# A change to a kernel

A Trainium2 kernel in Tile for eight cores. Each change is traced through the code before it is run; then its result is given, and at the end why.

## The inputs

From the reference program:

~~~python
D_MODEL = 1024
BATCH = 1
SEQ = 128
DEPTH = 1
DEC_BATCH = 1
DEC_SEQ = 256
PAST_LEN = 128
GRID_W = 64
FOURIER_WIDTH = D_MODEL
N_FOURIER_GROUPS = 8
FOURIER_GROUP_DIM = FOURIER_WIDTH // N_FOURIER_GROUPS
N_RET_HEADS = D_MODEL // 256
RET_HEAD_DIM = 128
RET_WIDTH = N_RET_HEADS * RET_HEAD_DIM
CHUNK = 128
IN_WIDTH = FOURIER_WIDTH + 4 * RET_WIDTH + 2 * D_MODEL
N_EXPERTS = 64
N_EXPERT_GROUPS = 8
TOPK_GROUPS = 4
TOP_K = 8
EXPERT_DIM = 256
SHARED_DIM = 256
ROUTED_SCALE = 2.5
ROPE_BASE = 10000.0
EPS = 1e-6
kernel_name = 'hybrid_fnet_retention_moe_diffusion_step'
_drawn_inputs = setup_float32
def setup_float32(seed: int = 0) -> dict:
    key = jax.random.key(0)
    ks = jax.random.split(key, 32)
    f32 = jnp.float32
    n = lambda i, shape, s: jax.random.normal(ks[i], shape, f32) * s
    gam = 1.0 - 2.0 ** (-5.0 - jnp.arange(N_RET_HEADS, dtype=f32))
    decay0 = jnp.log(gam) - jnp.log1p(-gam)
    st_shape = (DEC_BATCH, DEPTH, N_RET_HEADS, RET_HEAD_DIM, RET_HEAD_DIM)
    return {
        'x_prompt': n(0, (BATCH, SEQ, D_MODEL), 1.0),
        'x_sample': n(1, (DEC_BATCH, DEC_SEQ, D_MODEL), 1.0),
        'state_ret_fwd': n(2, st_shape, 0.5),
        'state_ret_bwd': n(3, st_shape, 0.5),
        'c': n(4, (DEC_BATCH, D_MODEL), 1.0),
        'c_ctx': n(5, (D_MODEL,), 1.0),
        'w_ada': n(6, (DEPTH, D_MODEL, 6 * D_MODEL), 0.5 * D_MODEL ** -0.5),
        'b_ada': n(7, (DEPTH, 6 * D_MODEL), 0.02),
        'norm1_g': 1.0 + n(8, (DEPTH, D_MODEL), 0.01),
        'norm2_g': 1.0 + n(9, (DEPTH, D_MODEL), 0.01),
        'w_in': n(10, (DEPTH, D_MODEL, IN_WIDTH), D_MODEL ** -0.5),
        'ret_decay_fwd': decay0[None] + n(11, (DEPTH, N_RET_HEADS), 0.01),
        'ret_decay_bwd': decay0[None] + n(12, (DEPTH, N_RET_HEADS), 0.01),
        'ret_gn_g': 1.0 + n(13, (DEPTH, RET_WIDTH), 0.01),
        'w_four_out': n(14, (DEPTH, FOURIER_WIDTH, D_MODEL), FOURIER_WIDTH ** -0.5),
        'w_ret_out': n(15, (DEPTH, RET_WIDTH, D_MODEL), RET_WIDTH ** -0.5),
        'w_out': n(16, (DEPTH, D_MODEL, D_MODEL), D_MODEL ** -0.5),
        'w_router': n(17, (DEPTH, D_MODEL, N_EXPERTS), D_MODEL ** -0.5),
        'router_bias': n(18, (DEPTH, N_EXPERTS), 0.01),
        'w_exp_gate': n(19, (DEPTH, N_EXPERTS, D_MODEL, EXPERT_DIM), D_MODEL ** -0.5),
        'w_exp_up': n(20, (DEPTH, N_EXPERTS, D_MODEL, EXPERT_DIM), D_MODEL ** -0.5),
        'w_exp_down': n(21, (DEPTH, N_EXPERTS, EXPERT_DIM, D_MODEL), EXPERT_DIM ** -0.5),
        'w_shared_gate': n(22, (DEPTH, D_MODEL, SHARED_DIM), D_MODEL ** -0.5),
        'w_shared_up': n(23, (DEPTH, D_MODEL, SHARED_DIM), D_MODEL ** -0.5),
        'w_shared_down': n(24, (DEPTH, SHARED_DIM, D_MODEL), SHARED_DIM ** -0.5),
        'final_norm_g': 1.0 + n(25, (D_MODEL,), 0.01),
    }
def setup_float32(seed=0):
    import zlib
    import numpy as np
    out = dict(_drawn_inputs(seed))
    spreads = {}
    factors = {'state_ret_fwd': 5.785,
     'state_ret_bwd': 4.86,
     'norm1_g': 5.297,
     'norm2_g': 3.075,
     'ret_gn_g': 6.639,
     'final_norm_g': 5.604}
    for name, (base, spread) in spreads.items():
        noise = np.random.default_rng([zlib.crc32(name.encode()), seed]).standard_normal(out[name].shape)
        drawn = base * np.exp(spread * noise) if base else spread * noise
        out[name] = __import__('jax').numpy.asarray(drawn.astype(out[name].dtype))
    for name, factor in factors.items():
        out[name] = (out[name] * factor).astype(out[name].dtype)
    return out
def setup_inputs():
    return {k: jnp.asarray(v).astype(jnp.bfloat16) for k, v in setup_float32(0).items()}
~~~

## The kernel

This version passes the check below. Parts that the changes do not touch are left out, as marked.

~~~python
import numpy as np
import ml_dtypes
from concourse import mybir, bass
BF = mybir.dt.bfloat16
F32 = mybir.dt.float32
F32R = mybir.dt.float32r
AF = mybir.ActivationFunctionType
ALU = mybir.AluOpType
AX = mybir.AxisListType
PE8 = ("core_a", "core_b", "hbm")
PE4 = ("core_a", "core_b")
EPS = 1e-6
# ... lines 13 to 25 left out
def _tables():
    nf = 32
    inv = 10000.0 ** (-np.arange(nf, dtype=np.float64) / nf)
    r = np.repeat(np.arange(4), 64).astype(np.float64)
# ... lines 30 to 43 left out
    ident = np.eye(128)
# ... lines 45 to 48 left out
    bf = np.ascontiguousarray(np.concatenate([_bf(ident), _bf(rot.T), _bf(center), hi, lo, _bf(np.triu(np.ones((128, 128))))], 1))
    f32 = np.ascontiguousarray(np.concatenate([cosT, sinT], 1).astype(np.float32))
    return bf, f32
def kernel(tc, ins, outs):
    nc = tc.nc
    G8 = [list(range(8))]
    V, S, T, P = nc.vector, nc.scalar, nc.tensor, nc.gpsimd
    pid = nc.partition_id()
    hid_ = pid // 2
    bft, f32t = _tables()
    bft_d = nc.inline_tensor(bft, name="bf_consts")
    f32_d = nc.inline_tensor(f32t, name="f32_consts")
# ... lines 61 to 70 stand in the diff
    vec2 = tile([16, 128], BF, "vec2")
    nc.scalar.dma_start(out=vec2[0:8, :], in_=ins["c"][0].rearrange("(a b) -> a b", b=128))
    nc.scalar.dma_start(out=vec2[8:16, :], in_=ins["c_ctx"].rearrange("(a b) -> a b", b=128))
    x_sb = p1.tile([128, 3, 1024], BF, name="x_sb", tag="x_sb")
    nc.scalar.dma_start(out=x_sb[:, 0:2, :], in_=ins["x_sample"][0].rearrange("(t p) d -> p t d", p=128))
    nc.scalar.dma_start(out=x_sb[:, 2, :], in_=ins["x_prompt"][0])
    wada = ins["w_ada"][0].rearrange("(k p) n -> p k n", p=128)
    wa1 = sb.tile([128, 8, 256], BF, name="wa1", tag="wsd")
    nc.sync.dma_start(out=wa1[:], in_=wada[:, :, bass.ds(pid * 256, 256)])
    cb = tile([128, bft.shape[1]], BF, "cb")
    idi = tile([128, 128], F32, "idi")
    P.iota(idi[:], [[1, 128]], base=0, channel_multiplier=-1, allow_small_or_imprecise_dtypes=True)
    ident_t = tile([128, 128], BF, "ident")
    V.tensor_scalar(ident_t[:], idi[:], 0.0, None, ALU.is_equal)
# ... lines 85 to 101 stand in the diff
    s0 = tile([128, 2, 128], BF, "s0")
    xo = tile([48, 1024], BF, "xo")
    wa2 = sb.tile([128, 8, 512], BF, name="wa2", tag="wsg")
    wfo = tile([128, 8, 1024], BF, "wfo")
    wro = tile([128, 4, 1024], BF, "wro")
    wout = tile([128, 8, 1024], BF, "wout")
# ... lines 108 to 113 stand in the diff
        load_qkvg(2)
        nc.sync.dma_start(out=cf[:], in_=f32_d[:, :])
        nc.sync.dma_start(out=s0[:, 0, :], in_=ins["state_ret_fwd"][0, 0, 0])
        nc.sync.dma_start(out=s0[:, 1, :], in_=ins["state_ret_bwd"][0, 0, 0])
        load_qkvg(3)
        nc.sync.dma_start(out=win[:, :, 640:896], in_=wi[:, :, bass.ds(3072 + pid * 256, 256)])
        nc.sync.dma_start(out=wa2[:], in_=wada[:, :, bass.ds(2048 + pid * 512, 512)])
        nc.sync.dma_start(out=xo[0:32, :], in_=ins["x_sample"][0][bass.ds(pid * 32, 32), :])
        nc.sync.dma_start(out=xo[32:48, :], in_=ins["x_prompt"][0][bass.ds(pid * 16, 16), :])
        nc.sync.dma_start(out=wfo[:], in_=ins["w_four_out"][0].rearrange("(k p) n -> p k n", p=128))
        nc.sync.dma_start(out=wro[:], in_=ins["w_ret_out"][0].rearrange("(k p) n -> p k n", p=128))
        nc.sync.dma_start(out=wout[:], in_=ins["w_out"][0].rearrange("(k p) n -> p k n", p=128))
        nc.sync.dma_start(out=wrt[:], in_=ins["w_router"][0].rearrange("(k p) n -> p k n", p=128))
        nc.sync.dma_start(out=rbias[:], in_=ins["router_bias"][:, :].broadcast_to([48, 64]))
# ... lines 128 to 132 left out
    def load_expert(e):
        g, d = weg[e], wed[e]
        nc.sync.dma_start(out=g[:, :, 0:256], in_=ins["w_exp_gate"][0, e].rearrange("(k p) n -> p k n", p=128))
        nc.sync.dma_start(out=g[:, :, 256:512], in_=ins["w_exp_up"][0, e].rearrange("(k p) n -> p k n", p=128))
        nc.sync.dma_start(out=d[:], in_=ins["w_exp_down"][0, e].rearrange("(k p) n -> p k n", p=128))
    def hold(e):
        for t_ in (weg[e][0:1, 0, 0:1], weg[e][0:1, 0, 256:257], wed[e][0:1, 0, 0:1]):
            P.memset(t_, 0.0)
    NPRE = 2
    alloc_experts(sb, range(NPRE))
    o = 0
    def nxt(n):
        nonlocal o
        r = cb[:, o:o + n]
# ... lines 147 to 150 left out
    for _ in range(2):
        cdsd, msd, c2a, ms2a = nxt(256), nxt(128), nxt(256), nxt(256)
        TB.append(dict(cdsd=cdsd, cd=cdsd[:, 0:128], msd=msd, ce=c2a[:, 0:256:2], co=c2a[:, 1:256:2], se=ms2a[:, 0:256:2], so=ms2a[:, 1:256:2]))
    tri = nxt(128)
    cosT, sinT = cf[:, 0:256], cf[:, 256:512]
    def const(val, dt, name):
        t = tile([128, 128], dt, name)
        V.memset(t[:].bitcast(F32) if dt == F32R else t[:], val)
        return t
    onesf = const(1.0, F32, "onesf")
    ones128 = const(1.0 / 128, F32R, "ones128")
    onesd = const(1.0 / 1024, F32R, "onesd")
    def split(hi, lo, src):
        S.copy(hi, src)
# ... lines 165 to 197 stand in the diff
                    T.matmul(mp[:, j], wt[:, k, j * 128:(j + 1) * 128], scTk[:, k], start=(k == 0), stop=(k == 7))
            mlo = tile([128, nt, 2], F32, name + "lo")
# ... lines 200 to 251 stand in the diff
        P.iota(ei[:], [[-128, 2], [1, 256]], base=0, channel_multiplier=-1, allow_small_or_imprecise_dtypes=True)
        darg = tile([128, 512], F32, "darg")
        emx = tile([128, 512], F32, "emx")
        V.tensor_scalar(darg[:], ei[:], 0.0, lg[:, 0:1], ALU.max, ALU.mult)
        V.tensor_scalar(emx[:], ei[:], 0.0, lg[:, 1:2], ALU.min, ALU.mult)
        V.tensor_sub(darg[:], darg[:], emx[:])
        DT = tile([128, 512], F32, "DT")
        S.activation(DT[:], darg[:], AF.Exp, bias=lnq[:, 0:1])
        iq = tile([128, 512], F32, "iq")
        P.iota(iq[:, 0:256], [[1, 256]], base=1, channel_multiplier=0, allow_small_or_imprecise_dtypes=True)
        P.iota(iq[:, 256:512], [[-1, 256]], base=256, channel_multiplier=0, allow_small_or_imprecise_dtypes=True)
        ik = tile([128, 2], F32, "ik")
        P.iota(ik[:, 0:1], [[0, 1]], base=127, channel_multiplier=-1, allow_small_or_imprecise_dtypes=True)
        P.iota(ik[:, 1:2], [[0, 1]], base=0, channel_multiplier=1, allow_small_or_imprecise_dtypes=True)
        qw = tile([128, 2, 256], F32, "qw")
        kw = tile([128, 2], F32, "kw")
        for j in range(2):
            S.activation(qw[:, j, :], iq[:, j * 256:(j + 1) * 256], AF.Exp, bias=lnq[:, 0:1], scale=lg[:, j:j + 1])
            S.activation(kw[:, j:j + 1], ik[:, j:j + 1], AF.Exp, scale=lg[:, j:j + 1])
        modT = tile([128, 48, 2], F32, "modT")
        V.tensor_tensor(modT[:, 0:16, :], m1a, vT[:, 0:16].unsqueeze(2).broadcast_to([128, 16, 2]), ALU.add)
        A1 = tile([128, 8, 2], F32, "A1")
        V.scalar_tensor_tensor(A1[:], modT[:, 8:16, :], 1.0, vT[:, 48:56].unsqueeze(2).broadcast_to([128, 8, 2]), ALU.add, ALU.mult)
        hTh = tile([128, 8, 384], BF, "hTh")
        hTl = tile([128, 8, 384], BF, "hTl")
        hT = (hTh, hTl)
# ... lines 278 to 294 stand in the diff
            pps = [new() for _ in cols]
            if cols == [None]:
                for t in range(3):
                    for d in range(8):
                        for h in range(2):
                            T.matmul(pps[0][:, t * 128:(t + 1) * 128], hT[h][:, d, t * 128:(t + 1) * 128], win[:, d, 256:384], start=(d == 0 and h == 0), stop=(d == 7 and h == 1))
                return pps
            for d in range(8):
                for pp, col in zip(pps, cols):
                    for h in range(2):
                        T.matmul(pp[:], win[:, d, col:col + 128], hT[h][:, d, :], start=(d == 0 and h == 0), stop=(d == 7 and h == 1))
            return pps
# ... lines 307 to 311 left out
        uh = tile([128, 384], BF, "uh")
        ul = tile([128, 384], BF, "ul")
        split(uh[:], ul[:], pu[:])
        def tb(n):
            return (TB[0][n], TB[1][n])
        fh = lateb[:].rearrange("p a b -> p (a b)")[:, 3072:3840].rearrange("p (t c) -> p t c", t=3)
        fl = lateb[:].rearrange("p a b -> p (a b)")[:, 3840:4608].rearrange("p (t c) -> p t c", t=3)
        fps = []
        for t in range(3):
            fvp = new(256)
            mm3(fvp[:], (uh[:, t * 128:(t + 1) * 128], ul[:, t * 128:(t + 1) * 128]), tb("cdsd"))
            fps.append(fvp)
        fsb = late(0, 3, F32)
        S.copy(fsb[:, 0, :], fps[0][:])
        V.tensor_tensor(fsb[:, 1, :], fsb[:, 0, :], fps[1][:], ALU.subtract)
        V.tensor_tensor(fsb[:, 0, :], fsb[:, 0, :], fps[1][:], ALU.add)
        S.copy(fsb[:, 2, :], fps[2][:])
        split(fh[:], fl[:], fsb[:])
        fop = new()
        for o_, t, c_, s_ in ((fop[:, 0:128], 0, "ce", "se"), (fop[:, 128:256], 1, "co", "so"), (fop[:, 256:384], 2, "cd", "msd")):
# ... lines 332 to 339 stand in the diff
            l_ = tile([128, 384], BF, nm + "l")
            split(h_[:], l_[:], pq_[:])
            pr = new(256)
            T.matmul(pr[:], rotT, h_[:, 0:256], start=True, stop=False)
            T.matmul(pr[:], rotT, l_[:, 0:256], start=False, stop=True)
            t1 = tile([128, 256], F32, f"rope_a{j}")
            V.tensor_tensor(t1[:], pq_[:, 0:256], cosT, ALU.mult)
            t2 = tile([128, 256], F32, f"rope_b{j}")
            V.tensor_tensor(t2[:], pr[:], sinT, ALU.mult)
            V.tensor_tensor(t1[:], t1[:], t2[:], ALU.add)
            split(h_[:, 0:256], l_[:, 0:256], t1[:])
            qk.append((h_, l_))
        (qh, ql), (kh, kl) = qk
        (pv,) = projs([None])
        vh = tile([128, 3, 128], BF, "vh")
        vl = tile([128, 3, 128], BF, "vl")
        split(vh[:], vl[:], pv[:].rearrange("p (a b) -> p a b", a=3))
        pTf = late(3, 3, F32)
        for j in range(2):
            sp = new(256)
            mm3(sp[:], (kh[:, j * 128:(j + 1) * 128], kl[:, j * 128:(j + 1) * 128]), (qh[:, 0:256], ql[:, 0:256]))
            V.tensor_tensor(pTf[:, j, :], sp[:], DT[:, j * 256:(j + 1) * 256], ALU.mult)
        sp = new(128)
        mm3(sp[:], (kh[:, 256:384], kl[:, 256:384]), (qh[:, 256:384], ql[:, 256:384]))
        V.tensor_tensor(pTf[:, 2, 0:128], sp[:], DT[:, 0:128], ALU.mult)
        pTh = lateb[:].rearrange("p a b -> p (a b)")[:, 4608:5376].rearrange("p (t c) -> p t c", t=3)
        pTl = lateb[:].rearrange("p a b -> p (a b)")[:, 5376:6144].rearrange("p (t c) -> p t c", t=3)
        split(pTh[:, 0:2], pTl[:, 0:2], pTf[:, 0:2])
        split(pTh[:, 2, 0:128], pTl[:, 2, 0:128], pTf[:, 2, 0:128])
        crs = tile([128, 2, 256], F32, "crs")
        for j in range(2):
            cr = new(256)
            T.matmul(cr[:], s0[:, j, :], qh[:, 0:256], start=True, stop=False)
            T.matmul(cr[:], s0[:, j, :], ql[:, 0:256], start=False, stop=True)
            V.tensor_tensor(crs[:, j, :], cr[:], qw[:, j, :], ALU.mult)
        V.tensor_tensor(crs[:, 0, :], crs[:, 0, :], crs[:, 1, :], ALU.add)
        op = new()
        for j in range(2):
            mm3(op[:, 0:256], (vh[:, j, :], vl[:, j, :]), (pTh[:, j, :], pTl[:, j, :]), j == 0, j == 1)
        mm3(op[:, 256:384], (vh[:, 2, :], vl[:, 2, :]), (pTh[:, 2, 0:128], pTl[:, 2, 0:128]))
        of = tile([128, 384], F32, "of")
        V.tensor_tensor(of[:, 0:256], op[:, 0:256], crs[:, 0, :], ALU.add)
        S.copy(of[:, 256:384], op[:, 256:384])
        oh = tile([128, 384], BF, "oh")
        ol = tile([128, 384], BF, "ol")
        split(oh[:], ol[:], of[:])
        ocp = new()
        T.matmul(ocp[:], center, oh[:], start=True, stop=False)
# ... lines 388 to 407 stand in the diff
        ktw = tile([128, 2, 128], BF, "ktw")
        ktf = tile([128, 128], F32, "ktwl")
        V.tensor_copy(ktf[:], ktp[:, 0])
        V.tensor_tensor(ktf[:], ktf[:], ktp[:, 1], ALU.add)
        for j in range(2):
            V.tensor_scalar(ktw[:, j, :], ktf[:], kw[:, j:j + 1], None, ALU.mult)
        stp = new(256)
        for j in range(2):
# ... lines 416 to 424 stand in the diff
                P.memset(t_, 0.0)
            for e in range(NPRE):
                hold(e)
            cc.wait_inc(cc.sems[0], inc, acquire=[rx[:]])
        nc.sync.dma_start(out=wsg[:, :, 0:256], in_=ins["w_shared_gate"][0].rearrange("(k p) n -> p k n", p=128))
        nc.sync.dma_start(out=wsg[:, :, 256:512], in_=ins["w_shared_up"][0].rearrange("(k p) n -> p k n", p=128))
# ... lines 431 to 442 stand in the diff
        for e in range(NPRE, 4):
            load_expert(e)
        SHARE = dict(ya="wfo", hgat="wfo", ysb="wout", mo="wsg", accA="wro", ST="rx", x2="mg", x2q="mg2", y="hp", h2f="g1e", mgb="fx", yT="h2T")
        def tile(shape, dt, name):
            if name in SHARE:
                pool = sb if SHARE[name] in ("wfo", "wout", "wsg", "wro", "rx") else p3
                return pool.tile(shape, dt, name=name, tag=SHARE[name])
            return p3.tile(shape, dt, name=name)
        xop = pt([128, 8, 48], BF, "tr", 2)
        for d in range(8):
# ... lines 453 to 459 stand in the diff
                s_ = src[:, :, c:c + 1].broadcast_to([128, 8, b - a])
                if g is None:
                    P.tensor_copy(t[:, :, a:b], s_)
# ... lines 463 to 468 stand in the diff
        g2e = expand("g2e", modT[:, 40:48, :])
        fo = pt([128, 8, 48], F32, "mm", 6)
        ro = pt([128, 8, 48], F32, "mm", 6)
        fx = tile([128, 2, 8, 48], BF, "fx")
        split(fx[:, 0], fx[:, 1], rx[:, :, 0:48])
        rr = tile([128, 2, 4, 48], BF, "rr")
        split(rr[:, 0], rr[:, 1], rx[:, 0:8:2, 48:96])
        for d in range(8):
            for k in range(8):
                for h in range(2):
                    T.matmul(fo[:, d, :], wfo[:, k, d * 128:(d + 1) * 128], fx[:, h, k, :], start=(k == 0 and h == 0), stop=(k == 7 and h == 1))
        for d in range(8):
            for k in range(4):
                for h in range(2):
                    T.matmul(ro[:, d, :], wro[:, k, d * 128:(d + 1) * 128], rr[:, h, k, :], start=(k == 0 and h == 0), stop=(k == 3 and h == 1))
# ... lines 484 to 491 stand in the diff
        mx = pt([128, 8, 48], F32, "mm", 6)
        for d in range(8):
            for k in range(8):
                for h in range(2):
                    T.matmul(mx[:, d, :], wout[:, k, d * 128:(d + 1) * 128], mgb[:, h, k, :], start=(k == 0 and h == 0), stop=(k == 7 and h == 1))
        x1 = tile([128, 8, 48], F32, "x1")
        V.tensor_tensor(x1[:], mx[:], g1e[:], ALU.mult)
# ... lines 499 to 509 stand in the diff
        h2T = tile([128, 8, 48], BF, "h2T")
        V.tensor_tensor(h2f[:], h2f[:], sh2e[:], ALU.add)
        h2l = tile([128, 8, 48], BF, "h2l")
        split(h2T[:], h2l[:], h2f[:])
        lgp = pt([48, 64], F32, "mm", 6)
        for d in range(8):
# ... lines 516 to 524 stand in the diff
        for g in range(8):
            V.max(m8[:, g, :], bi[:, g * 8:(g + 1) * 8])
        gs = tile([48, 8], F32, "gs")
        V.tensor_tensor(gs[:], m8[:, :, 0], m8[:, :, 1], ALU.add)
        gm8 = tile([48, 8], F32, "gm8")
        V.max(gm8[:], gs[:])
        V.tensor_scalar(gs[:], gs[:], gm8[:, 3:4], -1e30, ALU.is_lt, ALU.mult)
        V.tensor_tensor(bi[:].rearrange("p (g e) -> p g e", g=8), bi[:].rearrange("p (g e) -> p g e", g=8), gs[:].unsqueeze(2).broadcast_to([48, 8, 8]), ALU.add)
        t8 = tile([48, 8], F32, "t8")
        V.max(t8[:], bi[:])
        cw = tile([48, 64], F32, "cw")
        cs = tile([48, 1], F32, "cs")
        V.scalar_tensor_tensor(cw[:], bi[:], t8[:, 7:8], sc[:], ALU.is_ge, ALU.mult, accum_out=cs[:])
        V.reciprocal(cs[:], cs[:])
        V.tensor_scalar(cw[:], cw[:], cs[:], 2.5, ALU.mult, ALU.mult)
        hp = tile([48, 1088], BF, "hp")
        htp = pt([48, 1024], BF, "tr", 2)
        for d in range(8):
            T.transpose(htp[:, d * 128:(d + 1) * 128], h2T[:, d, :], ident)
        S.copy(hp[:, 0:1024], htp[:])
        P.tensor_copy(hp[:, 1024:1088], cw[:])
        hg = tile([128, 3, 1088], BF, "hg")
        with tc.collective(replica_groups=G8, shared_outs=[hg[:]], sems=1) as cc:
            inc = cc.remote_dma_broadcast_einops(hg[:], hp[:], remote_sem=cc.sems[0], repeat="R (b j) f -> S (R j) b f", sizes=dict(b=3, j=16))
            for e in range(4, 8):
                hold(e)
# ... lines 551 to 563 stand in the diff
        for d in range(8):
# ... lines 565 to 571 stand in the diff
    ownb = tile([128, 3, 8], BF, "ownb")
    V.tensor_copy(ownb[:], own[:])
    msk = tile([128, 3, 8], BF, "msk")
    V.tensor_scalar(msk[:], own[:], 0.0, None, ALU.is_gt)
    onesb = tile([128, 128], BF, "onesb")
    P.memset(onesb[:], 1.0)
    iotaC = tile([128, C], F32, "iotaC")
    P.iota(iotaC[:], [[1, C]], base=1, channel_multiplier=0, allow_small_or_imprecise_dtypes=True)
    mo = tile([128, 8, 8, 48], BF, "mo")
    accA = tile([128, 8, 384], BF, "accA")
    hgat = tile([128, 8, 8, C], BF, "hgat")
    ysb = tile([C, 8, 1024], BF, "ysb")
    ST = tile([C, 8, 384], BF, "ST")
# ... lines 585 to 587 left out
    with tc.psum_pool(name="ps3", bufs=1) as ps:
        def pt(shape, dt, tag, bufs):
            return ps.tile(shape, dt, name=tag, tag=tag, bufs=bufs)
        cum = pt([128, 3, 8], F32, "ga", 2)
# ... lines 592 to 595 left out
        V.tensor_tensor(pos[:], cum[:], msk[:], ALU.mult)
# ... lines 597 to 599 left out
        def gather(e0, e1):
            for d in range(8):
                gp = pt([128, 384], F32, "ga", 2)
# ... lines 603 to 605 left out
                (S.copy if d % 2 else V.tensor_copy)(hgat[:, d, e0:e1, :], gp[:, 0:n].rearrange("p (e c) -> p e c", c=C))
# ... lines 607 to 631 left out
        def scatter(es_, d, first, last):
            sp = pt([128, 384], F32, "sc", 2)
            for e in es_:
                T.matmul(sp[:], ysb[:, e, d * 128:(d + 1) * 128], ST[:, e, :], start=(e == es_[0]), stop=(e == es_[-1]))
            if first:
                S.copy(accA[:, d, :], sp[:])
            elif not last:
                V.tensor_tensor(accA[:, d, :], sp[:], accA[:, d, :], ALU.add)
            else:
                V.tensor_tensor(mo[:, :, d, :].rearrange("p s (b j) -> p b s j", b=3), sp[:].rearrange("p (b s j) -> p b s j", b=3, s=8),
                                accA[:, d, :].rearrange("p (b s j) -> p b s j", b=3, s=8), ALU.add)
# ... lines 643 to 654 left out
        for d in range(8):
            scatter([7], d, False, True)
    mr = tile([128, 384], BF, "mr")
    mov = mo[:].rearrange("p s d j -> p s (d j)")
    with tc.collective(replica_groups=G8, shared_outs=[mr[:]], shared_ins=[mov], sems=1) as cc:
        inc = cc.remote_dma_broadcast_einops(mr[:], mov, remote_sem=cc.sems[0], reduce="R p S f -> S p f", op=ALU.add)
        cc.wait_inc(cc.sems[0], inc, acquire=[mr[:]], acquire_for_writing=[mov])
    with tc.psum_pool(name="ps4", bufs=1) as ps:
        x2 = tile([128, 8, 48], F32, "x2")
        V.tensor_tensor(x2[:].rearrange("p d j -> p (d j)"), sh_o[:].rearrange("p d j -> p (d j)"), mr[:], ALU.add)
        V.tensor_tensor(x2[:], x2[:], g2e[:], ALU.mult)
# ... lines 666 to 676 stand in the diff
        yp = ps.tile([48, 1024], BF, name="yp")
        for d in range(8):
            T.transpose(yp[:, d * 128:(d + 1) * 128], yT[:, d, :], ident)
        y = tile([48, 1024], BF, "y")
        V.tensor_copy(y[:], yp[:])
    ya = tile([48, 8, 1024], BF, "ya")
    with tc.collective(replica_groups=G8, shared_outs=[ya[:]], sems=1) as cc:
        inc = cc.remote_dma_broadcast_einops(ya[:], y[:], remote_sem=cc.sems[0], repeat="R p f -> S p R f")
        cc.wait_inc(cc.sems[0], inc, acquire=[ya[:]])
    nc.sync.dma_start(out=outs[1][0].rearrange("(s p) d -> p s d", s=8), in_=ya[0:32])
    nc.scalar.dma_start(out=outs[0][0].rearrange("(s p) d -> p s d", s=8), in_=ya[32:48])
    es.close()
~~~

## The check

Each version is built for the chip and then run in the instruction-level simulator with its race detector on. The run must end, and the outputs must be finite and agree with the reference within bounds. A version can fail by a data race, a semaphore race, a deadlock, NaN or inf, wrong values, a read of memory that it has not written, or a refusal by the build. The simulator fills memory that was never written with NaN and refuses most reads of bytes that still belong to an earlier tile. Tile gives a tile its slot at its first write; tiles of one tag take their slots in the order in which the code first writes them, while other ready work may be reordered; a deadlock over slots is found when the kernel is built. The race detector takes semaphore waits and drains, with what follows from them, as order. Queue order serves between TensorE's matmuls and transposes, except in the row-tile case below; on another engine it does not order a compute instruction's write after an earlier compute instruction's read, whatever the distance. It also counts as data races, when nothing orders them, two engines on one PSUM bank and 32-partition quadrant, reads included; two matmuls from different row tiles of one tiling mode into one bank and quadrant; and two Pool instructions in which different Q7 cores both read or both write the same 16 partitions, the cores being counted from each operand's start partition. A wait on an engine's compute instruction covers its earlier compute instructions. Most reads of SBUF or PSUM bytes last written under another tensor's name are refused, padding included.

## Change 1, to the kernel above

~~~diff
--- before.py
+++ after.py
@@ -61,10 +61,11 @@
     from contextlib import ExitStack
     es = ExitStack()
     sb = es.enter_context(tc.sbuf_pool(name="sb", bufs=1))
+    es.enter_context(tc.manual_schedule(engines={mybir.EngineType.SP, mybir.EngineType.Pool}))
     es1 = ExitStack()
     p1 = es1.enter_context(tc.sbuf_pool(name="p1", bufs=1))
-    EARLY = set("""idi zz cf win xnT hTh hTl hfull0 hfull1 junk junk2 ei emx emn darg DT uh ul vec vec2 fh fl fsb st s0 sgc
-        qh kh ql kl rope_a0 rope_a1 rope_b0 rope_b1 qf kf vh vl sg pTf pTh pTl crs of oh ol osq orr qw ktw ktwl iq diag rsB onesf""".split())
+    EARLY = set("""idi zz cf win hTh hTl hfull0 hfull1 junk2 ei emx emn darg DT uh ul vec vec2 fh fl fsb s0 sgc
+        qh kh ql kl rope_a0 rope_a1 rope_b0 rope_b1 qf kf vh vl sg pTf pTh pTl crs of oh ol osq orr qw ktw ktwl iq rsB onesf""".split())
     def tile(shape, dt, name):
         return (p1 if name in EARLY else sb).tile(shape, dt, name=name)
     vec = tile([73, 128], BF, "vec")
@@ -85,17 +86,16 @@
     ident = ident_t[:]
     zz = tile([128, 512], BF, "zz")
     V.memset(zz[:], 0.0)
+    dec = tile([128, 2], BF, "dec")
+    nc.sync.dma_start(out=dec[:, 0:1], in_=ins["ret_decay_fwd"][:, :].broadcast_to([128, 1]))
+    nc.sync.dma_start(out=dec[:, 1:2], in_=ins["ret_decay_bwd"][:, :].broadcast_to([128, 1]))
     P.dma_start(out=vec[0:48, :], in_=ins["b_ada"][0].rearrange("(a b) -> a b", b=128))
     P.dma_start(out=vec[48:56, :], in_=ins["norm1_g"][0].rearrange("(a b) -> a b", b=128))
+    P.dma_start(out=vec[72:73, :], in_=ins["ret_gn_g"][:, :])
     P.dma_start(out=vec[56:64, :], in_=ins["norm2_g"][0].rearrange("(a b) -> a b", b=128))
     P.dma_start(out=vec[64:72, :], in_=ins["final_norm_g"].rearrange("(a b) -> a b", b=128))
-    P.dma_start(out=vec[72:73, :], in_=ins["ret_gn_g"][:, :])
-    dec = tile([128, 2], BF, "dec")
-    P.dma_start(out=dec[:, 0:1], in_=ins["ret_decay_fwd"][:, :].broadcast_to([128, 1]))
-    P.dma_start(out=dec[:, 1:2], in_=ins["ret_decay_bwd"][:, :].broadcast_to([128, 1]))
     win = tile([128, 8, 896], BF, "win")
     wi = ins["w_in"][0].rearrange("(k p) n -> p k n", p=128)
-    nc.sync.dma_start(out=win[:, :, 512:640], in_=wi[:, :, bass.ds(pid * 128, 128)])
     def load_qkvg(j):
         nc.sync.dma_start(out=win[:, :, j * 128:(j + 1) * 128], in_=wi[:, :, bass.ds(1024 + 512 * j + hid_ * 128, 128)])
     cf = tile([128, f32t.shape[1]], F32, "cf")
@@ -108,6 +108,7 @@
     wrt = tile([128, 8, 64], BF, "wrt")
     rbias = tile([48, 64], BF, "rbias")
     def load_mid():
+        nc.sync.dma_start(out=win[:, :, 512:640], in_=wi[:, :, bass.ds(pid * 128, 128)])
         load_qkvg(1)
         load_qkvg(0)
         nc.sync.dma_start(out=cb[:, 128:], in_=bft_d[:, 128:])
@@ -165,33 +166,47 @@
         V.tensor_tensor(lo, src, hi, ALU.subtract)
     epst = tile([128, 1], F32, "epst")
     V.memset(epst[:], EPS)
-    def rsqrt(out, in_, scale=1.0):
-        S.activation(out, in_, AF.Ln, bias=epst[0:out.shape[0], 0:1], scale=scale)
-        S.activation(out, out, AF.Exp, scale=-0.5)
-    def div1p(out, e, num):
-        V.tensor_scalar(e, e, 1.0, None, ALU.add)
-        V.reciprocal(e, e)
-        V.tensor_tensor(out, num, e, ALU.mult)
+    mhalf = sb.tile([128, 3], F32, name="mhalf")
+    P.memset(mhalf[:], -0.5)
+    def diag_bcast(out, rs, n, w):
+        for t in range(n):
+            dg = diagt[0:w, t, 0:w]
+            V.tensor_scalar(dg, ident[0:w, 0:w], rs[:, t:t + 1], None, ALU.mult)
+            T.matmul(out[:, t * w:(t + 1) * w], onesf[0:w, :], dg, start=True, stop=True)
+    diagt = sb.tile([128, 3, 128], F32, name="diagt")
+    onec = sb.tile([128, 2], F32R, name="onec")
+    V.memset(onec[:].bitcast(F32), 1.0)
+    dx = sb.tile([128, 2], F32, name="dx")
+    V.tensor_copy(dx[:], dec[:])
+    dab = sb.tile([128, 2], F32, name="dab")
+    V.tensor_scalar(dab[:], dx[:], -1.0, None, ALU.mult)
+    V.tensor_tensor(dab[:], dab[:], dx[:], ALU.min)
+    S.activation(dab[:], dab[:], AF.Exp)
+    S.activation(dab[:], dab[:], AF.Ln, bias=1.0)
+    lg = sb.tile([128, 2], F32, name="lg")
+    V.tensor_scalar(lg[:], dx[:], 0.0, None, ALU.min)
+    V.tensor_sub(lg[:], lg[:], dab[:])
     with tc.psum_pool(name="ps1", bufs=1) as ps:
         def pt(shape, dt, tag, bufs):
             return ps.tile(shape, dt, name=tag, tag=tag, bufs=bufs)
         warm = pt([128, 512], F32, "mm", 6)
         def heat(n, rhs):
             for i in range(n):
-                T.matmul(warm[:], zz[:, 0:128], rhs, start=True, stop=True)
+                T.matmul(warm[:, 0:rhs.shape[-1]], zz[:, 0:128], rhs, start=True, stop=True)
         heat(9, zz[:])
         vps = pt([128, 96], BF, "tr", 2)
         T.transpose(vps[:, 0:16], vec2[:, :], ident[0:16, 0:16])
         vT = tile([128, 96], F32, "vT")
         V.tensor_copy(vT[:, 72:88], vps[:, 0:16])
         sgc = tile([128, 16], F32, "sgc")
-        S.activation(sgc[:], vT[:, 72:88], AF.Exp, scale=-1.0)
+        S.activation(sgc[:], vT[:, 72:88], AF.Tanh, scale=0.5)
+        V.tensor_scalar(sgc[:], sgc[:], 1.0, 0.5, ALU.add, ALU.mult)
         scf = tile([128, 16], F32, "scf")
-        div1p(scf[:], sgc[:], vT[:, 72:88])
+        V.tensor_tensor(scf[:], sgc[:], vT[:, 72:88], ALU.mult)
         scT = tile([128, 2, 16], BF, "scT")
         split(scT[:, 0], scT[:, 1], scf[:])
         scTk = scT[:].rearrange("p h (c k) -> p k h c", c=2)
-        def mod_part(wt, nt, name):
+        def mod_mm(wt, nt, name):
             mp = pt([128, nt, 2, 2], F32, "mm", 6)
             for j in range(nt):
                 for k in range(8):
@@ -200,52 +215,37 @@
             V.tensor_copy(mlo[:], mp[:, :, 1])
             m = tile([128, nt * 2], F32, name)
             V.tensor_tensor(m[:].rearrange("p (t c) -> p t c", c=2), mp[:, :, 0], mlo[:], ALU.add)
-            ma = tile([128, 8, nt * 2], F32, name + "a")
-            with tc.collective(replica_groups=G8, shared_outs=[ma[:]], sems=1) as cc:
-                inc = cc.remote_dma_broadcast_einops(ma[:], m[:], remote_sem=cc.sems[0], repeat="R p f -> S p R f")
-                if nt == 2:
-                    P.memset(win[0:1, 0, 128:129], 0.0)
-                    P.memset(win[0:1, 0, 0:1], 0.0)
-                    P.memset(cb[0:1, 128:129], 0.0)
-                cc.wait_inc(cc.sems[0], inc, acquire=[ma[:]])
-            return ma[:].rearrange("p r (t c) -> p (r t) c", c=2)
-        m1a = mod_part(wa1, 2, "m1")
+            return m
+        m1 = mod_mm(wa1, 2, "m1")
+        m1a = tile([128, 8, 4], F32, "m1a")
+        with tc.collective(replica_groups=G8, shared_outs=[m1a[:]], sems=1) as cc:
+            inc = cc.remote_dma_broadcast_einops(m1a[:], m1[:], remote_sem=cc.sems[0], repeat="R p f -> S p R f")
+            P.memset(win[0:1, 0, 512:513], 0.0)
+            cc.wait_inc(cc.sems[0], inc, acquire=[m1a[:]])
+        m1a = m1a[:].rearrange("p r (t c) -> p (r t) c", c=2)
+        load_mid()
         vps = pt([128, 96], BF, "tr", 2)
         T.transpose(vps[:, 0:73], vec[:, :], ident[0:73, 0:73])
         V.tensor_copy(vT[:, 0:72], vps[:, 0:72])
-        V.tensor_copy(vT[:, 88:89], vps[:, 72:73])
+        V.tensor_scalar(vT[:, 88:89], vps[:, 72:73], 0.5, None, ALU.mult)
         load_mid()
         ss = tile([128, 3], F32, "ss")
-        junk = tile([128, 1024], BF, "junk")
+        rs = tile([128, 3], F32, "rs")
         junk2 = tile([128, 1024], BF, "junk2")
-        S.activation(junk[:], x_sb[:, 0, :], AF.Square, accum_out=ss[:, 0:1])
-        V.scalar_tensor_tensor(junk2[:], x_sb[:, 1, :], 1.0, x_sb[:, 1, :], ALU.mult, ALU.mult, accum_out=ss[:, 1:2])
-        S.activation(junk[:], x_sb[:, 2, :], AF.Square, accum_out=ss[:, 2:3])
-        rs = tile([128, 3], F32, "rs")
-        rsqrt(rs[:], ss[:], 1.0 / 1024)
-        rsp = pt([128, 384], F32, "mm", 6)
-        diag = tile([128, 3, 128], F32, "diag")
+        xT = p1.tile([128, 8, 384], BF, name="xT")
         for t in range(3):
-            V.tensor_scalar(diag[:, t, :], ident, rs[:, t:t + 1], None, ALU.mult)
-            T.matmul(rsp[:, t * 128:(t + 1) * 128], onesf[:], diag[:, t, :], start=True, stop=True)
-        rsB = tile([128, 384], F32, "rsB")
-        S.copy(rsB[:], rsp[:])
-        xnT = p1.tile([128, 8, 384], F32, name="xnT", tag="xnT")
-        for t in range(3):
+            V.scalar_tensor_tensor(junk2[:], x_sb[:, t, :], 1.0, x_sb[:, t, :], ALU.mult, ALU.mult, accum_out=ss[:, t:t + 1])
             xp = pt([128, 8, 128], BF, "tr", 2)
             for d in range(8):
                 T.transpose(xp[:, d, :], x_sb[:, t, d * 128:(d + 1) * 128], ident)
-            V.tensor_tensor(xnT[:, :, t * 128:(t + 1) * 128], xp[:], rsB[:, t * 128:(t + 1) * 128].unsqueeze(1).broadcast_to([128, 8, 128]), ALU.mult)
-        dx = tile([128, 2], F32, "dx")
-        V.tensor_copy(dx[:], dec[:])
-        dab = tile([128, 2], F32, "dab")
-        V.tensor_scalar(dab[:], dx[:], -1.0, None, ALU.mult)
-        V.tensor_tensor(dab[:], dab[:], dx[:], ALU.min)
-        S.activation(dab[:], dab[:], AF.Exp)
-        S.activation(dab[:], dab[:], AF.Ln, bias=1.0)
-        lg = tile([128, 2], F32, "lg")
-        V.tensor_scalar(lg[:], dx[:], 0.0, None, ALU.min)
-        V.tensor_sub(lg[:], lg[:], dab[:])
+            S.copy(xT[:, :, t * 128:(t + 1) * 128], xp[:])
+        P.tensor_scalar(rs[:], ss[:], 1.0 / 1024, EPS, ALU.mult, ALU.add)
+        P.tensor_tensor(rs[:], rs[:], mhalf[:], ALU.pow)
+        rsp = pt([128, 384], F32, "mm", 6)
+        diag_bcast(rsp, rs, 3, 128)
+        rsB = tile([128, 384], F32, "rsB")
+        S.copy(rsB[:], rsp[:])
+        heat(8, xT[:, 0:4, 0:128].rearrange("p a b -> p (a b)") if False else xT[:, 0, 0:384])
         lnq = tile([128, 1], F32, "lnq")
         V.memset(lnq[:], float(np.log(128.0 ** -0.5)))
         ei = tile([128, 512], F32, "ei")
@@ -278,17 +278,17 @@
         for d in range(8):
             hf = tile([128, 384], F32, f"hfull{d % 2}")
             for c, (a, b) in enumerate(((0, 256), (256, 384))):
-                S.activation(hTh[:, d, a:b], xnT[:, d, a:b], AF.Identity, bias=modT[:, d, c:c + 1], scale=A1[:, d, c:c + 1])
-                V.tensor_scalar(hf[:, a:b], xnT[:, d, a:b], A1[:, d, c:c + 1], modT[:, d, c:c + 1], ALU.mult, ALU.add)
-            P.tensor_tensor(hTl[:, d, :], hf[:], hTh[:, d, :], ALU.subtract)
-        pay = p1.tile([128, 8, 4, 48], F32, name="pay", tag="x_sb")
-        lateb = p1.tile([128, 12, 512], BF, name="lateb", tag="xnT")
+                V.scalar_tensor_tensor(hf[:, a:b], xT[:, d, a:b], A1[:, d, c:c + 1], rsB[:, a:b], ALU.mult, ALU.mult)
+                S.activation(hTh[:, d, a:b], hf[:, a:b], AF.Identity, bias=modT[:, d, c:c + 1])
+                V.scalar_tensor_tensor(hTl[:, d, a:b], hf[:, a:b], modT[:, d, c:c + 1], hTh[:, d, a:b], ALU.add, ALU.subtract)
+        pay = p1.tile([128, 8, 200], F32, name="pay", tag="x_sb")
+        lateb = p1.tile([128, 12, 512], BF, name="lateb")
         def late(a, n, dt):
             v = lateb[:, a:a + n, :].rearrange("p a b -> p (a b)")
             return (v.bitcast(F32) if dt == F32 else v).rearrange("p (t c) -> p t c", t=3)
         def shard(ap384, item, fn):
-            fn(pay[:, :, item, 0:32], ap384[:, 0:256].rearrange("p (s j) -> p s j", s=8))
-            fn(pay[:, :, item, 32:48], ap384[:, 256:384].rearrange("p (s j) -> p s j", s=8))
+            fn(pay[:, :, item * 48:item * 48 + 32], ap384[:, 0:256].rearrange("p (s j) -> p s j", s=8))
+            fn(pay[:, :, item * 48 + 32:item * 48 + 48], ap384[:, 256:384].rearrange("p (s j) -> p s j", s=8))
         def new(n=384):
             return pt([128, n], F32, "mm", 6)
         def projs(cols):
@@ -332,8 +332,8 @@
             mm3(o_, (fh[:, t, 0:128], fl[:, t, 0:128]), tb(c_), True, False)
             mm3(o_, (fh[:, t, 128:256], fl[:, t, 128:256]), tb(s_), False, True)
         for par in range(2):
-            V.tensor_copy(pay[:, :, 0, par:32:2], fop[:, par * 128:(par + 1) * 128].rearrange("p (s j) -> p s j", s=8))
-        V.tensor_copy(pay[:, :, 0, 32:48], fop[:, 256:384].rearrange("p (s j) -> p s j", s=8))
+            V.tensor_copy(pay[:, :, par:32:2], fop[:, par * 128:(par + 1) * 128].rearrange("p (s j) -> p s j", s=8))
+        V.tensor_copy(pay[:, :, 32:48], fop[:, 256:384].rearrange("p (s j) -> p s j", s=8))
         qk = []
         for j, (pq_, nm) in enumerate(((pq, "q"), (pk, "k"))):
             h_ = tile([128, 384], BF, nm + "h")
@@ -388,20 +388,28 @@
         T.matmul(ocp[:], center, ol[:], start=False, stop=True)
         osq = tile([128, 384], F32R, "osq")
         S.activation(osq[:], ocp[:], AF.Square)
-        vrp = new()
-        T.matmul(vrp[:], ones128[:], osq[:], start=True, stop=True)
+        vrp = new(6)
+        for t in range(3):
+            T.matmul(vrp[:, 2 * t:2 * t + 2], osq[:, t * 128:(t + 1) * 128], onec[:], start=True, stop=True)
+        rso = tile([128, 3], F32, "rso")
+        V.tensor_copy(rso[:], vrp[:, 0:6:2])
+        P.tensor_scalar(rso[:], rso[:], 1.0 / 128, EPS, ALU.mult, ALU.add)
+        P.tensor_tensor(rso[:], rso[:], mhalf[:], ALU.pow)
+        rop = new()
+        diag_bcast(rop, rso, 3, 128)
         orr = tile([128, 384], F32, "orr")
-        rsqrt(orr[:], vrp[:])
+        S.copy(orr[:], rop[:])
         V.tensor_tensor(orr[:], orr[:], ocp[:], ALU.mult)
         (pg,) = projs([384])
         sg = tile([128, 384], F32, "sg")
-        S.activation(sg[:], pg[:], AF.Sigmoid)
-        V.tensor_tensor(sg[:], sg[:], pg[:], ALU.mult)
+        S.activation(sg[:], pg[:], AF.Tanh, scale=0.5)
+        V.scalar_tensor_tensor(sg[:], sg[:], 1.0, pg[:], ALU.add, ALU.mult)
         V.scalar_tensor_tensor(orr[:], orr[:], vT[:, 88:89], sg[:], ALU.mult, ALU.mult)
         shard(orr, 1, V.tensor_copy)
-        m2a = mod_part(wa2, 4, "m2")
+        m2 = mod_mm(wa2, 4, "m2")
+        P.tensor_copy(pay[:, :, 192:200], m2[:].unsqueeze(1).broadcast_to([128, 8, 8]))
         for j, pgt in enumerate(projs([640, 768])):
-            shard(pgt, 2 + j, lambda o_, i_: S.activation(o_, i_, AF.Sigmoid))
+            shard(pgt, 2 + j, lambda o_, i_: S.activation(o_, i_, AF.Tanh, scale=0.5))
         ktp = pt([128, 2, 128], BF, "tr", 2)
         T.transpose(ktp[:, 0], kh[:, 256:384], ident)
         T.transpose(ktp[:, 1], kl[:, 256:384], ident)
@@ -416,9 +424,9 @@
             T.matmul(stp[:, j * 128:(j + 1) * 128], ktw[:, j, :], vh[:, 2, :], start=True, stop=True)
         st = tile([128, 256], BF, "st")
         V.tensor_copy(st[:], stp[:])
-        rx = tile([128, 8, 192], F32, "rx")
+        rx = tile([128, 8, 200], F32, "rx")
         with tc.collective(replica_groups=G8, shared_outs=[rx[:]], sems=1) as cc:
-            inc = cc.remote_dma_broadcast_einops(rx[:], pay[:].rearrange("p s i j -> p s (i j)"), remote_sem=cc.sems[0], rearrange="R p S f -> S p R f")
+            inc = cc.remote_dma_broadcast_einops(rx[:], pay[:], remote_sem=cc.sems[0], rearrange="R p S f -> S p R f")
             wsg = tile([128, 8, 512], BF, "wsg")
             wsd = tile([128, 2, 1024], BF, "wsd")
             for t_ in (wsg[0:1, 0, 0:1], wsg[0:1, 0, 256:257], wsd[0:1, 0, 0:1]):
@@ -431,12 +439,6 @@
         nc.sync.dma_start(out=wsd[:], in_=ins["w_shared_down"][0].rearrange("(k p) n -> p k n", p=128))
         for e in range(NPRE):
             load_expert(e)
-        sta = tile([128, 8, 256], BF, "sta")
-        with tc.collective(replica_groups=G8, shared_outs=[sta[:]], sems=1) as cc:
-            inc = cc.remote_dma_broadcast_einops(sta[:], st[:], remote_sem=cc.sems[0], repeat="R p f -> S p R f")
-            cc.wait_inc(cc.sems[0], inc, acquire=[sta[:]])
-        for j in range(2):
-            nc.scalar.dma_start(out=outs[2 + j][0, 0].rearrange("h p e -> p h e"), in_=sta[:, 0:8:2, j * 128:(j + 1) * 128])
         es1.close()
         p3 = es.enter_context(tc.sbuf_pool(name="p3", bufs=1, reuse_waits="tile"))
         alloc_experts(p3, range(NPRE, 8))
@@ -453,7 +455,7 @@
             T.transpose(xop[:, d, :], xo[:, d * 128:(d + 1) * 128], ident[0:48, 0:48])
         xoT = tile([128, 8, 48], F32, "xoT")
         V.tensor_copy(xoT[:], xop[:])
-        V.tensor_tensor(modT[:, 16:48, :], m2a, vT[:, 16:48].unsqueeze(2).broadcast_to([128, 32, 2]), ALU.add)
+        V.tensor_tensor(modT[:, 16:48, :].rearrange("p (r t) c -> p r t c", t=4), rx[:, :, 192:200].rearrange("p r (t c) -> p r t c", c=2), vT[:, 16:48].rearrange("p (r t) -> p r t", t=4).unsqueeze(3).broadcast_to([128, 8, 4, 2]), ALU.add)
         def expand(name, src, plus1=False, g=None):
             t = tile([128, 8, 48], F32, name)
             for c, (a, b) in enumerate(((0, 32), (32, 48))):
@@ -463,6 +465,7 @@
                 else:
                     V.scalar_tensor_tensor(t[:, :, a:b], s_, 1.0, g.unsqueeze(2).broadcast_to([128, 8, b - a]), ALU.add, ALU.mult)
             return t
+        V.tensor_scalar(modT[:, 16:24, :], modT[:, 16:24, :], 0.5, None, ALU.mult)
         g1e = expand("g1e", modT[:, 16:24, :])
         sh2e = expand("sh2e", modT[:, 24:32, :])
         A2e = expand("A2e", modT[:, 32:40, :], g=vT[:, 56:64])
@@ -484,8 +487,8 @@
         gv = rx[:, :, 96:192].rearrange("p r (i j) -> p r i j", i=2)
         mg = tile([128, 8, 48], F32, "mg")
         mg2 = tile([128, 8, 48], F32, "mg2")
-        V.tensor_tensor(mg[:].rearrange("p (r i) j -> p r i j", i=2), gv[:, 0:4], fo[:].rearrange("p (r i) j -> p r i j", i=2), ALU.mult)
-        V.tensor_tensor(mg2[:].rearrange("p (r i) j -> p r i j", i=2), gv[:, 4:8], ro[:].rearrange("p (r i) j -> p r i j", i=2), ALU.mult)
+        V.scalar_tensor_tensor(mg[:].rearrange("p (r i) j -> p r i j", i=2), gv[:, 0:4], 1.0, fo[:].rearrange("p (r i) j -> p r i j", i=2), ALU.add, ALU.mult)
+        V.scalar_tensor_tensor(mg2[:].rearrange("p (r i) j -> p r i j", i=2), gv[:, 4:8], 1.0, ro[:].rearrange("p (r i) j -> p r i j", i=2), ALU.add, ALU.mult)
         V.tensor_tensor(mg[:], mg[:], mg2[:], ALU.add)
         mgb = tile([128, 2, 8, 48], BF, "mgb")
         split(mgb[:, 0], mgb[:, 1], mg[:])
@@ -499,11 +502,18 @@
         V.tensor_tensor(x1[:], x1[:], xoT[:], ALU.add)
         x1q = tile([128, 8, 48], F32R, "x1q")
         S.activation(x1q[:], x1[:], AF.Square)
-        msp = pt([128, 48], F32, "mm", 6)
-        for d in range(8):
-            T.matmul(msp[:], onesd[:], x1q[:, d, :], start=(d == 0), stop=(d == 7))
-        r2 = tile([128, 48], F32, "r2")
-        rsqrt(r2[:], msp[:])
+        def tok_rstd(x_, ptf, name):
+            vp = ptf([48, 2])
+            for d in range(8):
+                T.matmul(vp[:], x_[:, d, :], onec[:], start=(d == 0), stop=(d == 7))
+            r_ = sb.tile([48, 1], F32, name=name)
+            V.tensor_copy(r_[:], vp[:, 0:1])
+            P.tensor_scalar(r_[:], r_[:], 1.0 / 1024, EPS, ALU.mult, ALU.add)
+            P.tensor_tensor(r_[:], r_[:], mhalf[0:48, 0:1], ALU.pow)
+            rp = ptf([128, 48])
+            diag_bcast(rp, r_, 1, 48)
+            return rp
+        r2 = tok_rstd(x1q, lambda sh: pt(sh, F32, "mm", 6), "r2")
         h2f = tile([128, 8, 48], F32, "h2f")
         V.tensor_tensor(h2f[:], x1[:], r2[:].unsqueeze(1).broadcast_to([128, 8, 48]), ALU.mult)
         V.tensor_tensor(h2f[:], h2f[:], A2e[:], ALU.mult)
@@ -516,9 +526,8 @@
             T.matmul(lgp[:], h2T[:, d, :], wrt[:, d, :], start=(d == 0), stop=False)
             T.matmul(lgp[:], h2l[:, d, :], wrt[:, d, :], start=False, stop=(d == 7))
         sc = tile([48, 64], F32, "sc")
-        S.activation(sc[:], lgp[:], AF.Exp, scale=-1.0)
-        V.tensor_scalar(sc[:], sc[:], 1.0, None, ALU.add)
-        V.reciprocal(sc[:], sc[:])
+        S.activation(sc[:], lgp[:], AF.Tanh, scale=0.5)
+        V.tensor_scalar(sc[:], sc[:], 0.5, 0.5, ALU.mult, ALU.add)
         bi = tile([48, 64], F32, "bi")
         V.tensor_tensor(bi[:], sc[:], rbias[:], ALU.add)
         m8 = tile([48, 8, 8], F32, "m8")
@@ -551,13 +560,19 @@
             cc.wait_inc(cc.sems[0], inc, acquire=[hg[:]])
         for e in range(4, 8):
             load_expert(e)
+        sta = tile([128, 8, 256], BF, "sta")
+        with tc.collective(replica_groups=G8, shared_outs=[sta[:]], sems=1) as cc:
+            inc = cc.remote_dma_broadcast_einops(sta[:], st[:], remote_sem=cc.sems[0], repeat="R p f -> S p R f")
+            cc.wait_inc(cc.sems[0], inc, acquire=[sta[:]])
+        for j in range(2):
+            nc.scalar.dma_start(out=outs[2 + j][0, 0].rearrange("h p e -> p h e"), in_=sta[:, 0:8:2, j * 128:(j + 1) * 128])
         shp = pt([128, 4, 48], F32, "mm", 6)
         for f in range(4):
             for d in range(8):
                 T.matmul(shp[:, f, :], wsg[:, d, f * 128:(f + 1) * 128], h2T[:, d, :], start=(d == 0), stop=(d == 7))
         shs = tile([128, 2, 48], F32, "shs")
-        S.activation(shs[:], shp[:, 0:2, :], AF.Exp, scale=-1.0)
-        div1p(shs[:], shs[:], shp[:, 0:2, :])
+        S.activation(shs[:], shp[:, 0:2, :], AF.Tanh, scale=0.5)
+        V.scalar_tensor_tensor(shs[:], shs[:], 1.0, shp[:, 0:2, :], ALU.add, ALU.mult)
         shh = tile([128, 2, 48], BF, "shh")
         V.tensor_tensor(shh[:], shs[:], shp[:, 2:4, :], ALU.mult)
         sho = pt([128, 8, 48], F32, "mm", 6)
@@ -565,7 +580,7 @@
             for f in range(2):
                 T.matmul(sho[:, d, :], wsd[:, f, d * 128:(d + 1) * 128], shh[:, f, :], start=(f == 0), stop=(f == 1))
         sh_o = tile([128, 8, 48], F32, "sh_o")
-        V.tensor_copy(sh_o[:], sho[:])
+        V.tensor_scalar(sh_o[:], sho[:], 0.5, None, ALU.mult)
     C = 96
     own = tile([128, 3, 8], F32, "own")
     V.tensor_copy(own[:], hg[:, :, 1024:1088][:, :, bass.ds(V.partition_id() * 8, 8)])
@@ -666,11 +681,7 @@
         V.tensor_tensor(x2[:], x2[:], x1[:], ALU.add)
         x2q = tile([128, 8, 48], F32R, "x2q")
         S.activation(x2q[:], x2[:], AF.Square)
-        msp = ps.tile([128, 48], F32, name="msp")
-        for d in range(8):
-            T.matmul(msp[:], onesd[:], x2q[:, d, :], start=(d == 0), stop=(d == 7))
-        r3 = tile([128, 48], F32, "r3")
-        rsqrt(r3[:], msp[:])
+        r3 = tok_rstd(x2q, lambda sh: ps.tile(sh, F32, name="msp", bufs=2), "r3")
         V.tensor_tensor(x2[:], x2[:], r3[:].unsqueeze(1).broadcast_to([128, 8, 48]), ALU.mult)
         yT = tile([128, 8, 48], BF, "yT")
         V.tensor_tensor(yT[:], x2[:], vT[:, 64:72].unsqueeze(2).broadcast_to([128, 8, 48]), ALU.mult)
~~~

### Trace

1. Hunks, in order.
- `manual_schedule` for SP and Pool; EARLY loses `xnT junk st diag`, keeps `onesf`.
- `dec` loads move to SP; the `ret_gn_g` load moves up; `win[:, :, 512:640]` moves into `load_mid`.
- `rsqrt`/`div1p` go. `mhalf`, `diagt`, `onec`, `diag_bcast` arrive in `sb`; `dx`/`dab`/`lg` move up.
- `heat` width follows `rhs`; sigmoids become Tanh.
- `mod_part` becomes `mod_mm`; only m1 has its own collective; `load_mid()` is added.
- `xnT` gives way to bf16 `xT`; `rs` comes from Pool `pow`; `hf`/`hTh`/`hTl` are recomputed.
- `pay` and `rx` become 8x200, with m2 at 192:200; `lateb` gets its own slot.
- Retention norm uses `vrp` [128,6], `rso`, `diag_bcast`.
- `sta` collective moves after the `hg` one.
- `modT[:, 16:48]` is read from `rx`; gate 1 is halved; `gv` gets +1.
- `tok_rstd` replaces both later norms.

2. Is `load_mid` now called twice? Yes: once after `m1a = m1a[:].rearrange(...)` and again at the unchanged `load_mid()` after `V.tensor_scalar(vT[:, 88:89], ...)`. Both calls write the same source bytes to the same tiles. No tile is allocated inside it, and nothing between the calls reads `win`, `cf` or `wa2`. Tile tracks the write after write and every later reader, so the result is only extra traffic.

3. Does program order on Pool or SP close a cycle? Pool meets `P.memset(win[0:1, 0, 512:513], 0.0)`, then the m1 wait, then `rs`, iotas, `rso`, the `pay` copy, the rx collective and holds. Each operand's producer is earlier in the code. SP meets the `load_mid` loads, then the `wsg`/`wsd` loads, whose slots held `wa2` and `wa1`; both are read in earlier `mod_mm` calls. No printed line makes an earlier instruction on either queue need a later one.

4. `heat(8, ...)` uses `warm` again. Tag "mm" has 6 slots: by then `warm`, `mp` and `rsp` have been written, so 3 slots remain. `xT[:, 0, 0:384]` has been filled by the three `S.copy` trips, t=0 columns 0:128 to t=2 columns 256:384. The false branch of the conditional is what runs, giving width 384. Nothing reads `warm`.

5. Modulation payload. `pay[:, :, 192:200]` takes `m2` [128,8] broadcast to [128,8,8]. Items: 0 at 0:48, 1 at 48:96, gates at 96:192, m2 at 192:200. The receiver reads exactly these ranges. Rank r owns 512 columns = 4 tiles of 128, so `(r t)` with t=4 over `modT[:, 16:48]` covers 32 tiles. The map holds.

6. Arithmetic of the Tanh forms. 1+tanh(x/2) is 2·sigmoid(x). For `sg` the half is in `vT[:, 88:89]`; for `gv` it is in `modT[:, 16:24]`, used by `g1e` alone; for `shs` it is in `sh_o`; `sc` and `sgc` halve in place. All factors cancel.

7. `hf` = x·A1·rsB, `hTh` = bf16(hf + bias), `hTl` = hf + bias − hTh. This is the former split. `rs` = (ss/1024 + EPS)^−0.5 matches the old scale. The Trainium skill does not say whether Pool's elementwise ops take `pow`; the finding cannot rest on it.

8. `vrp`: stationary `osq` 128x128, moving `onec` [128,2], output pairs 0:2, 2:4, 4:6, each with start and stop. `vrp[:, 0:6:2]` gives the sums by token, times 1/128. `diag_bcast(rop, rso, 3, 128)` then writes disjoint 128-column ranges of one bank, each a one-matmul group. The start flag clears bits, not data (the Trainium skill's PSUM page), so the three ranges survive.

9. `st` moved to `sb`, since its read now comes after `es1.close()`: `remote_dma_broadcast_einops(sta[:], st[:], ...)`. Its removal from EARLY keeps it alive. `sta` goes through the second `tile`, so to `p3`. Do other names now cross the close in the same way?

10. `diag_bcast` runs `T.matmul(out[..], onesf[0:w, :], dg, ...)` with three tensors. `diagt` is `sb.tile`, and `ident_t` is not in EARLY, so `sb`. `onesf = const(1.0, F32, "onesf")` calls the first `tile`, whose body is `(p1 if name in EARLY else sb)`, and the new EARLY ends `iq rsB onesf`. So `onesf` is a 512-byte tile of `p1`.

11. Who reads it, and when? In the first two uses (`rsp`, `rop`) `p1` is open. `tok_rstd` is called for `r2` after `es1.close()` and `p3 = es.enter_context(...)`, and for `r3` in ps4. Both call `diag_bcast(rp, r_, 1, 48)` and so read `onesf[0:48, :]`. In the old version the post-close norms multiplied by `onesd`, which is not in EARLY, and `onesf` was last read for `rsp`. The change creates a read after the pool is gone.

12. What lies on those bytes? `alloc_experts(p3, range(NPRE, 8))` claims six experts at 8 KiB + 4 KiB, 73728 bytes, at the front of `p3`. `p1` holds roughly 94 KB, and the other `p3` tiles printed add some 30 KB, so `p3` spans all of `p1`'s room, though placement is not printed. `load_expert` for 2 and 3 is written before `r2`, those for 4 to 7 after the `hg` collective and before `r3`. Nothing rewrites `onesf`. By `r3` its bytes very probably hold another tile's data.

13. Could reuse wait for the late reader? `reuse_waits="tile"` makes a `p3` tile wait on the `p1` tiles under it. If the release counted the `r3` read, an expert load under `onesf` would wait for `r3`, which needs that expert's output through `mr`: a cycle. If it counts only what came before the close, the read meets foreign bytes. The printed lines do not settle which; either way it is not sound.

14. Other names after the close: `mhalf`, `onec`, `diagt` are `sb`; `vT`, `modT`, `xo`, `rx` are not in EARLY. Space: `sb` loses `sta` 4096 and `m2a` 256 and gains about 2.4 KB; `p3` gains `sta`. Net growth is under 2 KB, and the total cannot be formed because later tiles are left out.

15. PSUM in ps4: `msp` with bufs=2 is two banks, `yp` one. The `[48,2]` and `[128,48]` tiles take one slot each.

16. Ranking: the one firm fault is `onesf` read after `es1.close()`. The likeliest first sign is a refused read of bytes that no longer belong to `onesf`; a slot deadlock or a build refusal are the lesser alternatives.

Verdict before the run: it reads memory that it has not written, or goes out of bounds (chance of passing: 7 in 100).

### Result

The version deadlocked.

~~~text
concourse.bass_interp.DeadlockException: Deadlock detected!
Core 0, ins I-789, BassTilePoolBoundary (release boundary of pool p1) from kernel.py::442 deadlocked waiting for instruction I-1193, InstMatmult from kernel.py::175 to complete in instruction I-789
Core 0, ins I-789, BassTilePoolBoundary (release boundary of pool p1) from kernel.py::442 deadlocked waiting for instruction I-2049, InstMatmult from kernel.py::175 to complete in instruction I-789
Core 0, ins I-789, BassTilePoolBoundary (release boundary of pool p1) from kernel.py::442 deadlocked waiting for instruction I-2098, BassTileRelease from test.py::544 to start in instruction I-789
Core 0, ins I-790, BassTilePoolBoundary (alloc boundary of pool p3) from kernel.py::443 deadlocked waiting for instruction I-789, BassTilePoolBoundary (release boundary of pool p1) from kernel.py::442 to start in instruction I-790
Core 0, ins I-805, InstDMACopy from kernel.py::136 deadlocked waiting for instruction I-790, BassTilePoolBoundary (alloc boundary of pool p3) from kernel.py::443 to complete in instruction I-805
Core 0, ins I-806, InstDMACopy from kernel.py::137 deadlocked waiting for instruction I-790, BassTilePoolBoundary (alloc boundary of pool p3) from kernel.py::443 to complete in instruction I-806
Core 0, ins I-806, InstDMACopy from kernel.py::137 deadlocked waiting for instruction I-805, InstDMACopy from kernel.py::136 to start in instruction I-806
Core 0, ins I-807, InstDMACopy from kernel.py::138 deadlocked waiting for instruction I-790, BassTilePoolBoundary (alloc boundary of pool p3) from kernel.py::443 to complete in instruction I-807
Core 0, ins I-807, InstDMACopy from kernel.py::138 deadlocked waiting for instr
~~~

## Trying a fix

Steps 10 to 13 found this: I-789, the release of `p1` at line 442, waits for I-1193 and I-2049, matmuls from line 175 in `diag_bcast`, which read `onesf`, while I-790 and expert loads wait for I-789. The repair must give `onesf` storage outliving `p1`. The message is cut.

~~~diff
--- before.py
+++ after.py
@@ -66,5 +66,5 @@
     p1 = es1.enter_context(tc.sbuf_pool(name="p1", bufs=1))
     EARLY = set("""idi zz cf win hTh hTl hfull0 hfull1 junk2 ei emx emn darg DT uh ul vec vec2 fh fl fsb s0 sgc
-        qh kh ql kl rope_a0 rope_a1 rope_b0 rope_b1 qf kf vh vl sg pTf pTh pTl crs of oh ol osq orr qw ktw ktwl iq rsB onesf""".split())
+        qh kh ql kl rope_a0 rope_a1 rope_b0 rope_b1 qf kf vh vl sg pTf pTh pTl crs of oh ol osq orr qw ktw ktwl iq rsB""".split())
     def tile(shape, dt, name):
         return (p1 if name in EARLY else sb).tile(shape, dt, name=name)
~~~

With `onesf` in `sb`, both late `tok_rstd` calls read live storage and the release of `p1` no longer depends on them. The first phase keeps its total; beside `p3`, `sb` grows by 512 bytes per partition, which may not fit. Left-out lines could hide another late read of `p1`, and the Tanh and `pow` values have not yet been checked. The doubled `load_mid()` should stay harmless. A pass is likelier than not. Chance of passing: 77 in 100.

The patched version was refused by the build.

~~~text
ValueError: Not enough space for pool "p3" with 112.65625 kb per partition, max_allocated=0 in MemoryType.SB. There was 112.5625 kb per partition left
Pool allocated at kernel.py:443
~~~

### A second try, on top of the first

The run does not refute the first cause: the patch fell short, because the build now stops on space before any deadlock can be tested. Pool `p3`, at line 443, needs 112.65625 kb and 112.5625 kb is left, so 0.09375 kb, or 96 bytes per partition, is missing. Moving `onesf`, 128 float32 values or 512 bytes, from `p1` to `sb` took that room: 113.0625 kb was left before. The change also left `ones128` and `onesd` in `sb` with no printed reader, since `onec` and `diag_bcast` took over their matmuls. Each holds 512 bytes. A repair has to free at least 96 bytes, in `p3` or beside it. Dropping `ones128` returns exactly what `onesf` took and alters no computed value; `onesd` can stay.

~~~diff
--- before.py
+++ after.py
@@ -160,5 +160,4 @@
         return t
     onesf = const(1.0, F32, "onesf")
-    ones128 = const(1.0 / 128, F32R, "ones128")
     onesd = const(1.0 / 1024, F32R, "onesd")
     def split(hi, lo, src):
~~~

Removing `ones128` gives `sb` back 512 bytes, so 113.0625 kb should be left for the 112.65625 kb of `p3`, a margin of 416 bytes. `onesf` still outlives `p1`, so the first cycle stays open. The risks are a left-out reader of `ones128`, which is unlikely, and a second fault in values, races or the SP and Pool order that no run has yet reached. The space question looks settled, so a pass is likely. Chance of passing: 80 in 100.

The patched version passed the check.

The pass confirms that the cycle is gone, that `p3` fits without `ones128`, and that values and order hold; the patched version was not run on a chip. It also shows that no left-out line needed `ones128`. The patch cures the fault and gives up nothing of the change, with no order added. Among the places that remain to tidy are `onesd`, with no printed reader, and the doubled `load_mid()`.

## Why change 1 failed

The rule, from the message: the release of a pool waits for every reader of its tiles, even one written after the close, and the boundary of the next pool on its bytes waits for that release. Before the change the norms after the close read `onesd` in `sb`, and the last printed reader of `onesf` came before it. The second rule, from the refusal: a tile moved under a tag of its own to a pool that stays open takes its bytes from every later pool beside it.

On a chip. The build stops while the instructions are being ordered, so no program exists and nothing reaches a chip.

The trace in hindsight. Steps 10 and 11 reached the cause, but the closing of step 11, a read "after the pool is gone", is false: the read is written after the close, and the pool is not released before it. Step 13 then left the outcome open: "The printed lines do not settle which". It allowed that a release might count only accesses before the close, and step 16 ranked a foreign read first. Step 12's closing, that by `r3` the bytes very probably hold another tile's data, falls with it: `p3` gets no bytes before `p1` is released. Step 13 also took the wait as one of a `p3` tile on the `p1` tiles under it, while the message has it between the boundaries of the two whole pools.

Step 13 looked for the cycle by way of `mr` and `r3`. A shorter one was printed: `x1q = tile([128, 8, 48], F32R, "x1q")` is a `p3` tile, and `r2` depends on it.

Step 3's closing, that no printed line makes an earlier instruction on SP or Pool need a later one, is false. On SP, the early expert copies into `p3` wait through the boundaries for the `r3` matmul, which needs `mr`, and so the experts that later copies on SP load. On Pool, the `P.tensor_copy` of `expand("g1e", ...)` writes a `p3` tile, so it waits through the same boundaries for the `r2` matmul, which needs the later `ALU.pow` on Pool.

Step 14 rightly said that the space total cannot be formed from the printed lines. The refusal supplied it: the failing version had 0.40625 kb, or 416 bytes, to spare at `p3`, less than the 512 bytes of `onesf`. The patched version has that margin again.

To carry over. When a change adds a reader of an old constant, check which pool holds that constant and whether any call comes after that pool is closed. A late reader that needs tiles of the next pool on the same bytes makes a deadlock at build, and not a stale read. A repair that moves the constant to a longer-lived pool must also find its bytes, and a constant whose last reader has gone can supply them.
